# A change to a kernel

A Trainium2 kernel in Tile. Each change is traced through the code before it is run; then its result is given, and at the end why.

## The inputs

From the reference program:

~~~python
D_MODEL = 2048
BATCH = 1
SEQ = 512
DEPTH = 2
GRID_W = 64
CTX_LEN = 256
EPS = 1e-6
ROPE_BASE = 10000.0
CHUNK = 64
Q_BLOCK = 128
RET_HEADS = 4
RET_HD = 128
D_RET = RET_HEADS * RET_HD
GDN_HEADS = 4
GDN_HD = 128
D_GDN = GDN_HEADS * GDN_HD
GDN_CONV = 5
MLA_HEADS = 8
MLA_NOPE = 128
MLA_ROPE = 64
MLA_VD = 128
MLA_Q_RANK = 768
MLA_KV_RANK = 512
D_MLA = MLA_HEADS * MLA_VD
MLA_SCALE = (MLA_NOPE + MLA_ROPE) ** -0.5
D_MIX = D_RET + D_GDN + D_MLA
IN_SPLITS = (D_RET, D_RET, D_RET, D_RET,
             D_GDN, D_GDN, D_GDN, D_GDN, 2 * GDN_HEADS, 2 * GDN_HEADS,
             MLA_Q_RANK, MLA_KV_RANK, MLA_ROPE, D_MLA)
D_IN = sum(IN_SPLITS)
kernel_name = 'hybrid_ret_gdn_mla_prefix_dit'
_drawn_inputs = setup_inputs
def setup_inputs(seed: int = 0) -> dict:
    key = jax.random.key(seed)
    ks = jax.random.split(key, 20)
    f32 = jnp.float32
    def normal(k, shape, scale):
        return jax.random.normal(k, shape, f32) * scale
    def gain(k, shape):
        return 1.0 + 0.02 * jax.random.normal(k, shape, f32)
    base_decay = jnp.log(1.0 - 2.0 ** (-5.0 - jnp.arange(RET_HEADS, dtype=f32)))
    ret_log_decay = base_decay * jnp.exp(0.1 * jax.random.normal(ks[8], (DEPTH, 2, RET_HEADS), f32))
    dt = jnp.exp(jax.random.uniform(ks[10], (DEPTH, 2, GDN_HEADS), f32, math.log(1e-3), math.log(1e-1)))
    gdn_dt_bias = dt + jnp.log(-jnp.expm1(-dt))
    gdn_a_log = jnp.log(jax.random.uniform(ks[11], (DEPTH, 2, GDN_HEADS), f32, 1.0, 16.0))
    return {
        'x': normal(ks[0], (BATCH, SEQ, D_MODEL), 1.0),
        'c': normal(ks[1], (BATCH, D_MODEL), 1.0),
        'ctx': normal(ks[2], (BATCH, CTX_LEN, D_MODEL), 1.0),
        'c_ctx': normal(ks[3], (D_MODEL,), 1.0),
        'ada_w': normal(ks[4], (DEPTH, D_MODEL, 3 * D_MODEL), 0.5 * D_MODEL ** -0.5),
        'ada_b': normal(ks[5], (DEPTH, 3 * D_MODEL), 0.02),
        'norm_w': gain(ks[6], (DEPTH, D_MODEL)),
        'w_in': normal(ks[7], (DEPTH, D_MODEL, D_IN), D_MODEL ** -0.5),
        'ret_log_decay': ret_log_decay,
        'ret_norm_w': gain(ks[9], (DEPTH, RET_HD)),
        'gdn_conv_w': normal(ks[12], (DEPTH, GDN_CONV, 3 * D_GDN), GDN_CONV ** -0.5),
        'gdn_a_log': gdn_a_log,
        'gdn_dt_bias': gdn_dt_bias,
        'gdn_norm_w': gain(ks[13], (DEPTH, GDN_HD)),
        'mla_q_norm_w': gain(ks[14], (DEPTH, MLA_Q_RANK)),
        'mla_w_qb': normal(ks[15], (DEPTH, MLA_Q_RANK, MLA_HEADS * (MLA_NOPE + MLA_ROPE)), MLA_Q_RANK ** -0.5),
        'mla_kv_norm_w': gain(ks[16], (DEPTH, MLA_KV_RANK)),
        'mla_w_kvb': normal(ks[17], (DEPTH, MLA_KV_RANK, MLA_HEADS * (MLA_NOPE + MLA_VD)), MLA_KV_RANK ** -0.5),
        'w_out': normal(ks[18], (DEPTH, D_MIX, D_MODEL), D_MIX ** -0.5),
        'final_norm_w': gain(ks[19], (D_MODEL,)),
    }
def setup_inputs(seed=0):
    import zlib
    import numpy as np
    out = dict(_drawn_inputs(seed))
    spreads = {}
    factors = {'ada_b': 2.975,
     'norm_w': 8.0,
     'ret_norm_w': 8.0,
     'gdn_norm_w': 8.0,
     'mla_q_norm_w': 8.0,
     'mla_w_qb': 4.093,
     'mla_kv_norm_w': 8.0,
     'final_norm_w': 2.916}
    for name, (base, spread) in spreads.items():
        noise = np.random.default_rng([zlib.crc32(name.encode()), seed]).standard_normal(out[name].shape)
        drawn = base * np.exp(spread * noise) if base else spread * noise
        out[name] = __import__('jax').numpy.asarray(drawn.astype(out[name].dtype))
    for name, factor in factors.items():
        out[name] = (out[name] * factor).astype(out[name].dtype)
    return out
~~~

## The kernel

This version passes the check below. Parts that the changes do not touch are left out, as marked.

~~~python
import math
from contextlib import ExitStack
import numpy as np
import concourse.bass as bass
import concourse.tile as tile
from concourse import mybir
from concourse._compat import with_exitstack
F32 = mybir.dt.float32
F32R = mybir.dt.float32r
F16 = mybir.dt.float16
AF = mybir.ActivationFunctionType
ALU = mybir.AluOpType
# ... lines 13 to 15 left out
P = 128
DM = 2048
NL = 512
NX = 256
NT = NL + NX
DEPTH = 2
KD = DM // P
EPS = 1e-6
GRID_W = 64
ROPE_BASE = 10000.0
HD = 128
C_RET = 0
C_GDN = 2048
C_AB = 4096
C_CQ = 4112
C_CKV = 4880
C_KR = 5392
C_MG = 5456
NCH = 6
NLEV = 7
LOW = 20000
def _rope_tables(dim):
    rows = NL // GRID_W
    row = np.repeat(np.arange(rows), GRID_W).astype(np.float32)
    col = np.tile(np.arange(GRID_W), rows).astype(np.float32)
    q = dim // 4
# ... lines 42 to 78 stand in the diff
    blocks.append(sel)
    cst = np.concatenate(blocks, axis=1).astype(np.float32)
# ... lines 81 to 88 left out
    rope = np.concatenate([cos_r, sin_r], axis=1).astype(np.float32)
    ropem = np.concatenate([np.tile(cos_m, (2, 1)), np.tile(sin_m, (2, 1))], axis=1).astype(np.float32)
# ... lines 91 to 101 left out
):
    nc = tc.nc
    V, S, G, T = nc.vector, nc.scalar, nc.gpsimd, nc.tensor
    dma = nc.sync.dma_start
# ... lines 106 to 111 stand in the diff
        return ps.tile([P, 512], F32, name=name, tag="z", bufs=3)
    def pm(name="m"):
        return ps.tile([P, 1024], F32, name=name, tag="m", bufs=2)
    def pc(name="ch"):
# ... lines 116 to 130 stand in the diff
    V.memset(one1, 1.0)
    ident16 = const.tile([P, P], F16, name="ident16")
    V.tensor_copy(ident16, ident)
# ... lines 134 to 176 stand in the diff
        raw = wp.tile([P, 8, P], F32, name="raw", tag="raw", bufs=2)
        for ap, c0, ncol in segs:
            dma(out=raw[:, :n, c0:c0 + ncol],
                in_=ap[k0 * P:(k0 + n) * P].rearrange("(k p) c -> p k c", p=P))
        out_ = []
        for q0 in range(0, n, 4):
            q = min(4, n - q0)
            wh = wp.tile([P, 4, P], F32R, name="wh", tag="wh", bufs=3)
            wl = wp.tile([P, 4, P], F32R, name="wl", tag="wl", bufs=3)
            split(wh[:, :q, :m], wl[:, :q, :m], raw[:, q0:q0 + q, :m])
            out_ += [(wh[:, j, :m], wl[:, j, :m]) for j in range(q)]
        return out_
    def pmm(ws, xs, k0, nk, m, zl, zc):
        for j, (wh, wl) in enumerate(ws):
            k = k0 + j
            xh, xl = xs[k]
            for w, xx, first, last in ((wh, xh, True, False), (wh, xl, False, False), (wl, xh, False, True)):
                st, sp = first and k == 0, last and k == nk - 1
                T.matmul(zl[:m], lhsT=w, rhs=xx[:, NX:], start=st, stop=sp)
                if zc is not None:
                    T.matmul(zc[:m, :NX], lhsT=w, rhs=xx[:, :NX], start=st, stop=sp)
    def proj(segs, xs, m, need_ctx, ticks=False):
        nk = len(xs)
        zl = pz("zl")
        zc = pz("zc") if need_ctx else None
        for k0 in range(0, nk, 8):
            n = min(8, nk - k0)
            pmm(load_w(segs, k0, n, m), xs, k0, nk, m, zl, zc)
# ... lines 205 to 220 stand in the diff
            S.activation(out=dst[:m, 0:NX], in_=zc[:m, :NX], func=AF.Copy, scale=scale)
    def rsqrt(v, y, t):
        S.activation(out=y, in_=v, func=AF.Ln)
        S.activation(out=y, in_=y, func=AF.Exp, scale=-0.5)
        S.activation(out=t, in_=y, func=AF.Square)
        V.tensor_tensor(out=t, in0=t, in1=v, op=ALU.mult)
        V.tensor_scalar(out=t, in0=t, scalar1=-0.5, scalar2=1.5, op0=ALU.mult, op1=ALU.add)
        V.tensor_tensor(out=v, in0=y, in1=t, op=ALU.mult)
    def colsum(sq, lo):
        m = pm("ss")
        T.matmul(m[:, :NL], lhsT=ones, rhs=sq[:, NX:NT], start=True, stop=True)
# ... lines 232 to 238 stand in the diff
            V.tensor_scalar(out=v[:, :NX], in0=m[:, NL:NT], scalar1=inv, scalar2=EPS, op0=ALU.mult, op1=ALU.add)
        rsqrt(v[:, lo:NT], y[:, lo:NT], t[:, lo:NT])
        return v
    def sigmoid(e, src):
        S.activation(out=e, in_=src, func=AF.Abs)
        S.activation(out=e, in_=e, func=AF.Exp, scale=-1.0)
        S.activation(out=e, in_=e, func=AF.Ln, bias=one1[:e.shape[0]])
        V.scalar_tensor_tensor(out=e, in0=src, scalar=0.0, in1=e, op0=ALU.min, op1=ALU.subtract)
        S.activation(out=e, in_=e, func=AF.Exp)
    def silu_mul(dst, src, e):
        sigmoid(e, src)
        V.tensor_tensor(out=dst, in0=src, in1=e, op=ALU.mult)
    gate_d = [[dr.tile([P, NT], F32, name=f"gate_d{l}_{j}") for j in range(16)] for l in range(DEPTH)]
    mix_d = [[dr.tile([P, NT], F32, name=f"mix_d{l}_{j}") for j in range(16)] for l in range(DEPTH)]
    x_d = [[dr.tile([P, NT], F32, name=f"x_d{l}_{j}") for j in range(KD)] for l in range(DEPTH)]
    cq_d = [[dr.tile([P, NT], F32, name=f"cq_d{l}_{j}") for j in range(10)] for l in range(DEPTH)]
    rs_d = [[dr.tile([P, NT], F32, name=f"rs_d{l}_{j}") for j in range(2)] for l in range(DEPTH)]
    kr_d = [dr.tile([64, NT], F32, name=f"kr_d{l}") for l in range(DEPTH)]
    cs32 = const.tile([P, KD, 32], F32, name="cs32")
# ... lines 258 to 268 stand in the diff
            T.matmul(q[:, 2 * j:2 * j + 2], lhsT=e[:, j * P:(j + 1) * P], rhs=sel, start=True, stop=True)
        V.tensor_tensor(out=ada_t[l][:, n0:n0 + n, :],
                        in0=q[:, :2 * n].rearrange("p (a b) -> p a b", b=2),
                        in1=par[l, 0][:, n0:n0 + n].unsqueeze(2).to_broadcast([P, n, 2]), op=ALU.add)
        if 16 <= n0 < 32:
            k0 = n0 - 16
            V.tensor_scalar(out=s1[l][:, k0:k0 + n, :], in0=ada_t[l][:, n0:n0 + n, :],
                            scalar1=1.0, scalar2=None, op0=ALU.add)
            V.tensor_tensor(out=s1[l][:, k0:k0 + n, :], in0=s1[l][:, k0:k0 + n, :],
                            in1=par[l, 0][:, 48 + k0:48 + k0 + n].unsqueeze(2).to_broadcast([P, n, 2]), op=ALU.mult)
# ... lines 279 to 292 stand in the diff
        dma(out=raw, in_=ada_w[l, qd * 512:(qd + 1) * 512, s * 256:(s + 1) * 256].rearrange("(k p) c -> p k c", p=P))
        z = pz("ada")
        for g in range(4):
# ... lines 296 to 326 stand in the diff
        hh, hl = lslot(f"hh{k}"), lslot(f"hl{k}")
# ... lines 328 to 385 stand in the diff
                zl, zc = proj_in(l, (c0), hs, lo_ctx)
                z, e = ev("gz"), ev("ge")
# ... lines 388 to 391 left out
            accs = {}
            def latent(c0, j, need_ctx):
                kind = 0 if j < 6 else 1
                zl, zc = proj_in(l, (c0), hs, need_ctx)
                e = ev("ce")
# ... lines 397 to 415 stand in the diff
                dma(out=g[:, lo:NT], in_=gate_d[l][j][:, lo:])
                V.tensor_tensor(out=o[:, lo:], in0=o[:, lo:], in1=g[:, lo:NT], op=ALU.mult)
                dma(out=mix_d[l][j][:, lo:], in_=o[:, lo:])
            def kr_ab():
                zl, zc = proj_in(l, C_KR, hs, True)
# ... lines 421 to 466 left out
            def conv_in(dst, c0, grp, need_ctx):
# ... lines 468 to 482 left out
                e = mk("ce")
                silu_mul(dst[:, lo:NT], y[:, lo:NT], e[:, lo:NT])
# ... lines 485 to 491 stand in the diff
                g, be, gcol, egl, ekd, nbe = gs
                qT = pt("qT")
                qlo = NX if last else 0
# ... lines 495 to 513 left out
                for d in range(2):
# ... lines 515 to 534 left out
                    m = pm("qkp")
                    for n in qch:
# ... lines 537 to 543 stand in the diff
                        T.matmul(m[:, sl], lhsT=kT[:, sl], rhs=kT[:, sl], start=True, stop=True)
                    for n in range(NCH):
# ... lines 546 to 585 left out
                    for _ in range(2):
                        m = pm("rp")
# ... lines 588 to 594 stand in the diff
                            sl = slice(n * P, (n + 1) * P)
                            T.matmul(m[:, sl], lhsT=X[:, sl], rhs=R[:, sl], start=True, stop=True)
# ... lines 597 to 601 left out
                    for n in order:
                        sl = slice(n * P, (n + 1) * P)
                        p_ = pc("chain")
                        if St is None:
# ... lines 606 to 626 stand in the diff
                                V.scalar_tensor_tensor(out=S2, in0=St, scalar=egl[:, n, cl:cl + 1],
                                                       in1=p_[:, 2 * P:3 * P], op0=ALU.mult, op1=ALU.add)
# ... lines 629 to 639 left out
            def ret_head(h):
                qlo = NX if last else 0
                pq = []
                for which in range(2):
                    need = which == 1 or not last
                    lo = 0 if need else NX
# ... lines 646 to 657 stand in the diff
                    split(hi[:, lo:], lo_[:, lo:], z[:, lo:])
                    pq.append((hi, lo_))
                (qh, ql), (kh, kl) = pq
                zl, zc = proj_in(l, (C_RET + 1024 + h * P), hs, True)
# ... lines 662 to 664 left out
                for n in range(NCH):
                    T.transpose(m[:, n * P:(n + 1) * P], z[:, n * P:(n + 1) * P], ident)
                vh, vl = pt("vh", F32R), pt("vl", F32R)
# ... lines 668 to 674 stand in the diff
                    V.tensor_scalar(out=tb[:, o:o + 448], in0=dl[:, :448], scalar1=0.0, scalar2=la, op0=ALU.max, op1=ALU.mult)
# ... lines 676 to 718 left out
            fill = [lambda j=j: gate(C_RET + 1536 + j * P, j) for j in range(4)]
# ... lines 720 to 749 stand in the diff
            for j in range(10):
                kind = 0 if j < 6 else 1
# ... lines 752 to 756 left out
                hi, lo_ = lslot("ch"), lslot("cl")
                split(hi[:, lo:], lo_[:, lo:], t[:, lo:])
# ... lines 759 to 775 stand in the diff
            ropes = {}
            def up(h):
                if h % 2 == 0:
                    segs = [(wq[:, (h + e) * 192 + 128:(h + e) * 192 + 192], 64 * e, 64) for e in range(2)]
                    zl, zc = proj(segs, cq, P, not last)
# ... lines 781 to 788 stand in the diff
                for seg, xs, need in ((wq[:, h * 192:h * 192 + P], cq, not last), (wkv[:, h * 256:h * 256 + P], ckv, True),
                                      (wkv[:, h * 256 + P:h * 256 + 2 * P], ckv, True)):
                    zl, zc = proj([(seg, 0, P)], xs, P, need)
# ... lines 792 to 815 left out
            def softmax(src, dst):
                mx, sm_, rc = sm("mx", [P, 1]), sm("sm_", [P, 1]), sm("rc", [P, 1])
                V.tensor_reduce(out=mx, in_=src, op=ALU.max, axis=AX.X)
                V.tensor_scalar(out=mx, in0=mx, scalar1=-SC, scalar2=None, op0=ALU.mult)
                S.activation(out=dst, in_=src, func=AF.Exp, bias=mx, scale=SC, accum_out=sm_)
                V.reciprocal(rc, sm_)
# ... lines 822 to 835 stand in the diff
                for j in range(NCH):
                    so = 512 + j * P if j < 2 else (j - 2) * P
# ... lines 838 to 845 stand in the diff
                        T.matmul(acc, lhsT=a[:, sl], rhs=b, start=j == 0 and n == 0, stop=j == NCH - 1 and n == 2)
                V.tensor_tensor(out=res[:, NX:], in0=acc, in1=g[:, NX:], op=ALU.mult)
                if not last:
# ... lines 849 to 855 stand in the diff
                    for j in range(2):
# ... lines 857 to 864 stand in the diff
                        sl = slice(j * P, (j + 1) * P)
                        js = slice(256 * j, 256 * j + 256)
# ... lines 867 to 925 stand in the diff
_OUTS = [((1, 512, 2048), 'float32')]
def kernel(**inputs):
# ... lines 928 to 935 left out
    for name, a in feed.items():
        arrays[f"in_{name}_dram"] = a
        args.append(nc.dram_tensor(f"in_{name}_dram", a.shape, _mybir.dt.from_np(a.dtype), kind="ExternalInput").ap())
    for i, (shape, dtype) in enumerate(_OUTS):
        dt = _mybir.dt.from_np(np.dtype(dtype))
        args.append(nc.dram_tensor(f"out_{i}_dram", shape, dt, kind="ExternalOutput").ap())
# ... lines 942 to 946 left out
~~~

## The check

Each version is built for the chip and then run in the instruction-level simulator with its race detector on. The run must end, and the outputs must be finite and agree with the reference within bounds. A version can fail by a data race, a semaphore race, a deadlock, NaN or inf, wrong values, a read of memory that it has not written, or a refusal by the build. The simulator fills memory that was never written with NaN and refuses most reads of bytes that still belong to an earlier tile. Tile gives a tile its slot at its first write; tiles of one tag take their slots in the order in which the code first writes them, while other ready work may be reordered; a deadlock over slots is found when the kernel is built. The race detector takes semaphore waits and drains, with what follows from them, as order. Queue order serves between TensorE's matmuls and transposes, except in the row-tile case below; on another engine it does not order a compute instruction's write after an earlier compute instruction's read, whatever the distance. It also counts as data races, when nothing orders them, two engines on one PSUM bank and 32-partition quadrant, reads included; two matmuls from different row tiles of one tiling mode into one bank and quadrant; and two Pool instructions in which different Q7 cores both read or both write the same 16 partitions, the cores being counted from each operand's start partition. A wait on an engine's compute instruction covers its earlier compute instructions. Most reads of SBUF or PSUM bytes last written under another tensor's name are refused, padding included.

## Change 1, to the kernel above

~~~diff
--- before.py
+++ after.py
@@ -42,37 +42,27 @@
     inv = (np.float32(ROPE_BASE) ** (-np.arange(q, dtype=np.float32) / np.float32(q))).astype(np.float32)
     cos = np.zeros((dim, NL), np.float32)
     sin = np.zeros((dim, NL), np.float32)
-    perm = np.zeros((dim, dim), np.float32)
     for half, pos in enumerate((row, col)):
         ang = inv[:, None] * pos[None, :]
         for part in range(2):
             o = half * 2 * q + part * q
             cos[o:o + q] = np.cos(ang)
-            sin[o:o + q] = np.sin(ang)
-        o = half * 2 * q
-        for j in range(q):
-            perm[o + q + j, o + j] = -1.0
-            perm[o + j, o + q + j] = 1.0
-    return cos, sin, perm
+            sin[o:o + q] = np.sin(ang) * (1.0 if part else -1.0)
+    return cos, sin
 def _consts():
     i = np.arange(P)
     r, c = i[:, None], i[None, :]
     big = np.float32(1e30)
     blocks = [np.eye(P)]
-    cos_r, sin_r, perm_r = _rope_tables(HD)
-    cos_m, sin_m, perm_m = _rope_tables(64)
-    blocks.append(perm_r)
-    pm = np.zeros((P, P))
-    pm[:64, :64] = perm_m
-    pm[64:, 64:] = perm_m
-    blocks.append(pm)
+    cos_r, sin_r = _rope_tables(HD)
+    cos_m, sin_m = _rope_tables(64)
     blocks.append((r <= c) * 1.0)
     blocks.append((r >= c) * 1.0)
     blocks.append(np.where(c >= r, 0.0, -big))
     blocks.append(np.where(c <= r, 0.0, -big))
     blocks.append(np.where(c < r, 0.0, big))
     blocks.append(np.where(c > r, 0.0, big))
-    sel = np.zeros((P, P))
+    sel = np.zeros((P, 2))
     for g in range(4):
         for j in range(2):
             sel[32 * g + j, j] = 1.0
@@ -106,6 +96,7 @@
     const = ctx.enter_context(tc.tile_pool(name="const", bufs=1))
     lp = ctx.enter_context(tc.tile_pool(name="lp", bufs=32))
     wp = ctx.enter_context(tc.tile_pool(name="wp", bufs=2))
+    wk = ctx.enter_context(tc.tile_pool(name="wk", bufs=1))
     ps = ctx.enter_context(tc.tile_pool(name="ps", bufs=1, space=PSUM))
     dr = ctx.enter_context(tc.tile_pool(name="dr", bufs=1, space=DRAM))
     def pz(name="z"):
@@ -116,15 +107,28 @@
         return ps.tile([P, 512], F32, name=name, tag="ch", bufs=1)
     def lslot(name):
         return lp.tile([P, NT], F32R, name=name, tag="L")
+    BUFS = {"t": 4, "ev": 3, "p": 6, "d": 4, "xr": 1, "lacc": 1}
+    def w_(tag, name, dt=F32):
+        return wk.tile([P, NT], dt, name=name, tag=tag, bufs=BUFS[tag])
+    mk = lambda name: w_("t", name)
+    ev = lambda name: w_("ev", name)
+    def abuf(name, n):
+        return wk.tile([P, 1024], F32, name=name, tag="a", bufs=1)[:, :n]
+    def hbuf(name, n, dt):
+        t = wk.tile([P, 2048 // mybir.dt.size(dt)], dt, name=name, tag="h", bufs=5)
+        return t[:, :n]
+    XTAGS = ["ev"] * 3 + ["a", "xr", "lacc"] + ["d"] * 4 + ["p"] * 6
+    def xtile(k):
+        return abuf(f"xt{k}", NT) if XTAGS[k] == "a" else w_(XTAGS[k], f"xt{k}")
     S.preload_act_table_set("natural_log_exp_and_others")
-    cst = const.tile([P, 10 * P], F32, name="cst")
+    cst = const.tile([P, 7 * P + 2], F32, name="cst")
     dma(out=cst, in_=k_cst)
     blk = lambda j: cst[:, j * P:(j + 1) * P]
-    ident, rot_r, rot_m = blk(0), blk(1), blk(2)
-    gmask = (blk(3), blk(4))
-    neg_t = (blk(5), blk(6))
-    pos_s = (blk(7), blk(8))
-    sel = cst[:, 9 * P:9 * P + 2]
+    ident = blk(0)
+    gmask = (blk(1), blk(2))
+    neg_t = (blk(3), blk(4))
+    pos_s = (blk(5), blk(6))
+    sel = cst[:, 7 * P:7 * P + 2]
     ones = const.tile([P, P], F32, name="ones")
     V.memset(ones, 1.0)
     one1 = const.tile([P, 1], F32, name="one1")
@@ -134,43 +138,37 @@
     lev16 = const.tile([P, 2, NLEV, P], F16, name="lev16")
     def bc_rows(name, src, n):
         t = const.tile([P, n], F32, name=name)
-        dma(out=t, in_=src.partition_broadcast(P))
+        G.dma_start(out=t, in_=src.partition_broadcast(P))
         return t
     ld_b = bc_rows("ld_b", ret_log_decay.rearrange("l d h -> (l d h)"), 16)
     al_b = bc_rows("al_b", gdn_a_log.rearrange("l d h -> (l d h)"), 16)
     dt_b = bc_rows("dt_b", gdn_dt_bias.rearrange("l d h -> (l d h)"), 16)
     ngx = const.tile([P, 16], F32, name="ngx")
-    S.activation(out=ngx, in_=al_b, func=AF.Exp)
-    V.tensor_scalar(out=ngx, in0=ngx, scalar1=-1.0, scalar2=None, op0=ALU.mult)
     par = {}
-    def load_params(pool):
-        rows = lambda ap: ap.rearrange("(n p) -> n p", p=P)
-        for l in range(DEPTH):
-            for half in range(2):
-                st = pool.tile([P, P], F32, name="pst", tag="pst", bufs=1)
-                V.memset(st, 0.0)
-                if half == 0:
-                    dma(out=st[0:48], in_=rows(ada_b[l]))
-                    dma(out=st[48:64], in_=rows(norm_w[l]))
-                    dma(out=st[64:80], in_=rows(final_norm_w))
-                    dma(out=st[80:96], in_=rows(c[0]))
-                    dma(out=st[96:112], in_=rows(c_ctx))
-                else:
-                    for j in range(5):
-                        dma(out=st[12 * j:12 * j + 12], in_=rows(gdn_conv_w[l, j]))
-                    dma(out=st[60:66], in_=rows(mla_q_norm_w[l]))
-                    dma(out=st[66:70], in_=rows(mla_kv_norm_w[l]))
-                    dma(out=st[70:71], in_=rows(ret_norm_w[l]))
-                    dma(out=st[71:72], in_=rows(gdn_norm_w[l]))
-                p_ = pc("pst_ps")
-                T.transpose(p_[:, :P], st, ident)
-                d = const.tile([P, P], F32, name=f"par{l}{half}")
-                V.tensor_copy(d, p_[:, :P])
-                par[l, half] = d
+    rows = lambda ap: ap.rearrange("(n p) -> n p", p=P)
+    def col_params(parts, n, name):
+        st = mk("pst")
+        V.memset(st[:, :P], 0.0)
+        o = 0
+        for ap in parts:
+            r = ap.shape[0] // P
+            G.dma_start(out=st[o:o + r, :P], in_=rows(ap))
+            o += r
+        p_ = pz("pst_ps")
+        T.transpose(p_[:, :P], st[:, :P], ident)
+        d = const.tile([P, n], F32, name=name)
+        V.tensor_copy(d, p_[:, :n])
+        return d
+    def load_params(l):
+        par[l, 0] = col_params([ada_b[l], norm_w[l], final_norm_w], 80, f"par{l}0")
+        par[l, 1] = col_params([gdn_conv_w[l, j] for j in range(5)] +
+                               [mla_q_norm_w[l], mla_kv_norm_w[l], ret_norm_w[l], gdn_norm_w[l]], 72, f"par{l}1")
     def split(hi, lo, src):
         S.copy(hi, src)
         V.tensor_tensor(out=lo, in0=src, in1=hi.bitcast(F32), op=ALU.subtract)
-    def load_w(segs, k0, n, m):
+    def load_w(segs, k0, n, m, first=True):
+        if not first:
+            return load_w_(segs, k0, n, m)
         with tc.high_priority():
             return load_w_(segs, k0, n, m)
     def load_w_(segs, k0, n, m):
@@ -205,16 +203,29 @@
             if ticks:
                 tick()
         return zl, zc
-    first_segs = [[(w_in[0][:, C_KR:C_KR + 64], 0, 64), (w_in[0][:, C_AB:C_AB + 16], 64, 16)],
-                  [(w_in[0][:, C_GDN:C_GDN + P], 0, P)], [(w_in[0][:, C_GDN + 512:C_GDN + 512 + P], 0, P)]]
+    FIRST = (C_KR, C_GDN, C_GDN + 512)
     ready = {}
+    def in_segs(l, c0):
+        if c0 == C_KR:
+            return [(w_in[l][:, C_KR:C_KR + 64], 0, 64), (w_in[l][:, C_AB:C_AB + 16], 64, 16)], 80
+        return [(w_in[l][:, c0:c0 + P], 0, P)], P
+    def first_groups(l, produce):
+        hs = []
+        za, zb = pm("f1"), pm("f2")
+        zs = [(pz("zl"), pz("zc")), (za[:, :512], za[:, 512:] if l < DEPTH - 1 else None), (zb[:, :512], zb[:, 512:])]
+        for qd in range(4):
+            hs += produce(qd)
+            for c0, (zl, zc) in zip(FIRST, zs):
+                segs, m = in_segs(l, c0)
+                pmm(load_w(segs, 4 * qd, 4, m, False), hs, 4 * qd, KD, m, zl, zc)
+        for c0, z in zip(FIRST, zs):
+            ready[l, c0] = z
+        return hs
     def proj_in(l, c0, hs, need_ctx):
-        if l == 0 and c0 in ready:
-            return ready.pop(c0)
-        if c0 == C_KR:
-            segs = [(w_in[l][:, C_KR:C_KR + 64], 0, 64), (w_in[l][:, C_AB:C_AB + 16], 64, 16)]
-            return proj(segs, hs, 80, need_ctx, True)
-        return proj([(w_in[l][:, c0:c0 + P], 0, P)], hs, P, need_ctx, True)
+        if (l, c0) in ready:
+            return ready.pop((l, c0))
+        segs, m = in_segs(l, c0)
+        return proj(segs, hs, m, need_ctx, True)
     def evac(dst, zl, zc, m=P, scale=1.0):
         S.activation(out=dst[:m, NX:NT], in_=zl[:m], func=AF.Copy, scale=scale)
         if zc is not None:
@@ -232,7 +243,7 @@
         if lo == 0:
             T.matmul(m[:, NL:NT], lhsT=ones, rhs=sq[:, :NX], start=True, stop=True)
         return m
-    def rstd_from(m, mk, lo, inv):
+    def rstd_from(m, lo, inv):
         v, y, t = mk("rv"), mk("ry"), mk("rt")
         V.tensor_scalar(out=v[:, NX:NT], in0=m[:, :NL], scalar1=inv, scalar2=EPS, op0=ALU.mult, op1=ALU.add)
         if lo == 0:
@@ -258,11 +269,11 @@
     ada_t = [const.tile([P, 48, 2], F32, name=f"ada_t{l}") for l in range(DEPTH)]
     s1 = [const.tile([P, KD, 2], F32, name=f"s1_{l}") for l in range(DEPTH)]
     def prep_c():
-        sil = const.tile([P, 32], F32, name="sil")
-        silu_mul(sil, par[0, 0][:, 80:112], const.tile([P, 32], F32, name="sile"))
+        cc = col_params([c[0], c_ctx], 32, "cc")
+        silu_mul(cc, cc, mk("sile")[:, :32])
         V.memset(cs32, 0.0)
         for j in range(2):
-            V.tensor_copy(cs32[:, :, j], sil[:, 16 * j:16 * j + 16])
+            V.tensor_copy(cs32[:, :, j], cc[:, 16 * j:16 * j + 16])
     def ada_finish(l, n0, n, e, alloc):
         q = alloc("ada_q")
         for j in range(n):
@@ -279,14 +290,14 @@
     def ada_early(l, s):
         z = pc("ada")
         for k in range(KD):
-            raw = lp.tile([P, 512], F32, name="araw", tag="L")
+            raw = hbuf("araw", 512, F32)
             dma(out=raw, in_=ada_w[l, k * P:(k + 1) * P, s * 512:(s + 1) * 512])
             g = k % 4
             T.matmul(z[32 * g:32 * g + 32], lhsT=cs32[:, k, :], rhs=raw,
                      start=k < 4, stop=k >= 12, tile_position=(0, 32 * g))
-        e = lp.tile([P, 512], F32, name="ada_e", tag="L")
-        S.copy(e, z)
-        ada_finish(l, 4 * s, 4, e, pc)
+        e = mk("ada_e")
+        S.copy(e[:, :512], z)
+        ada_finish(l, 4 * s, 4, e, pz)
     ada_state = {}
     def ada_quad(l, s, qd):
         raw = wp.tile([P, 4, 256], F32, name="araw", tag="raw", bufs=2)
@@ -296,31 +307,31 @@
             T.matmul(z[32 * g:32 * g + 32, :256], lhsT=cs32[:, 4 * qd + g, :], rhs=raw[:, g, :],
                      start=True, stop=True, tile_position=(0, 32 * g))
         if qd == 0:
-            ada_state[0] = wp.tile([P, 256], F32, name="ada_e", tag="ada_e", bufs=1)
+            ada_state[0] = wp.tile([P, 256], F32, name="ada_e", tag="ada_e", bufs=2)
             S.copy(ada_state[0], z[:, :256])
         else:
             e = ada_state[0]
             V.tensor_tensor(out=e, in0=e, in1=z[:, :256], op=ALU.add)
         if qd == 3:
-            ada_finish(l, 2 * s, 2, ada_state[0], pz)
+            ada_state[1] = (l, 2 * s, 2, ada_state[0], pz)
     ada_jobs = iter([(0, s, q) for s in range(16, 24) for q in range(4)] +
                     [(1, s, q) for s in range(24) for q in range(4)])
     def tick():
+        if 1 in ada_state:
+            ada_finish(*ada_state.pop(1))
         j = next(ada_jobs, None)
         if j:
             ada_quad(*j)
-    def xtags(pool):
-        return lambda name: pool.tile([P, NT], F32, name=name, tag="xt", bufs=4)
-    def sq_acc(acc, first, src, lo, mk):
+    def sq_acc(acc, first, src, lo):
         if first:
             S.activation(out=acc[:, lo:NT], in_=src, func=AF.Square)
         else:
             t = mk("sq")
             S.activation(out=t[:, lo:NT], in_=src, func=AF.Square)
             V.tensor_tensor(out=acc[:, lo:NT], in0=acc[:, lo:NT], in1=t[:, lo:NT], op=ALU.add)
-    def make_h(l, k, xt, rstd, mk):
+    def make_h(l, k, xk, rstd):
         t = mk("hx")
-        V.tensor_tensor(out=t, in0=xt[:, k, :], in1=rstd, op=ALU.mult)
+        V.tensor_tensor(out=t, in0=xk, in1=rstd, op=ALU.mult)
         for a, b, j in ((NX, NT, 0), (0, NX, 1)):
             S.activation(out=t[:, a:b], in_=t[:, a:b], func=AF.Identity,
                          scale=s1[l][:, k, j:j + 1], bias=ada_t[l][:, k, j:j + 1])
@@ -328,58 +339,51 @@
         split(hh, hl, t)
         return hh, hl
     def start():
-        with tc.tile_pool(name="xp0", bufs=1) as xp:
-            mk = xtags(xp)
-            load_params(xp)
-            prep_c()
-            for o in range(0, 2 * NLEV * P, 768):
-                w = min(768, 2 * NLEV * P - o)
-                lv = mk("lv")
-                dma(out=lv[:, :w], in_=k_lev[:, o:o + w])
-                V.tensor_copy(lev16.rearrange("p a b c -> p (a b c)")[:, o:o + w], lv[:, :w])
-            xt = xp.tile([P, KD, NT], F32, name="xt_all")
-            acc = xp.tile([P, NT], F32, name="acc")
-            for qd in range(4):
-                for i in range(NCH):
-                    src = ctxt[0, i * P:(i + 1) * P] if i < 2 else x[0, (i - 2) * P:(i - 1) * P]
-                    n = mk("xn")
-                    dma(out=n[:, :512], in_=src[:, qd * 512:(qd + 1) * 512])
-                    m = pm("xtp")
-                    for j in range(4):
-                        T.transpose(m[:, j * P:(j + 1) * P], n[:, j * P:(j + 1) * P], ident)
-                    V.tensor_copy(xt[:, 4 * qd:4 * qd + 4, i * P:(i + 1) * P],
-                                  m[:, :512].rearrange("p (a b) -> p a b", b=P))
-            for k in range(KD):
-                sq_acc(acc, k == 0, xt[:, k, :], 0, mk)
-            rstd = rstd_from(colsum(acc, 0), mk, 0, 1.0 / DM)
-            hs = []
-            za, zb = pm("f1"), pm("f2")
-            zs = [(pz("zl"), pz("zc")), (za[:, :512], za[:, 512:]), (zb[:, :512], zb[:, 512:])]
-            for qd in range(4):
-                ada_early(0, qd)
-                ada_early(0, 4 + qd)
-                for k in range(4 * qd, 4 * qd + 4):
-                    hs.append(make_h(0, k, xt, rstd, mk))
-                for gi, (zl, zc) in enumerate(zs):
-                    m = 80 if gi == 0 else P
-                    pmm(load_w(first_segs[gi], 4 * qd, 4, m), hs, 4 * qd, KD, m, zl, zc)
-            for c0, z in zip((C_KR, C_GDN, C_GDN + 512), zs):
-                ready[c0] = z
-            for k in range(KD):
-                dma(out=x_d[0][k], in_=xt[:, k, :])
+        prep_c()
+        load_params(0)
+        xn = []
+        for qd in range(4):
+            for i in range(NCH):
+                src = ctxt[0, i * P:(i + 1) * P] if i < 2 else x[0, (i - 2) * P:(i - 1) * P]
+                n = lp.tile([P, 512], F32, name="xn", tag="L")
+                dma(out=n, in_=src[:, qd * 512:(qd + 1) * 512])
+                xn.append(n)
+        xt = []
+        acc = mk("acc")
+        for k in range(KD):
+            m = pm("xtp")
+            for i in range(NCH):
+                T.transpose(m[:, i * P:(i + 1) * P], xn[6 * (k // 4) + i][:, (k % 4) * P:(k % 4 + 1) * P], ident)
+            t = xtile(k)
+            V.tensor_copy(t, m[:, :NT])
+            xt.append(t)
+            sq_acc(acc, k == 0, t, 0)
+        rstd = rstd_from(colsum(acc, 0), 0, 1.0 / DM)
+        def produce(qd):
+            ada_early(0, qd)
+            ada_early(0, 4 + qd)
+            return [make_h(0, k, xt[k], rstd) for k in range(4 * qd, 4 * qd + 4)]
+        hs = first_groups(0, produce)
+        for k in range(KD):
+            dma(out=x_d[0][k], in_=xt[k])
+        for o in range(0, 2 * NLEV * P, 768):
+            w = min(768, 2 * NLEV * P - o)
+            lv = mk("lv")
+            dma(out=lv[:, :w], in_=k_lev[:, o:o + w])
+            V.tensor_copy(lev16.rearrange("p a b c -> p (a b c)")[:, o:o + w], lv[:, :w])
+        S.activation(out=ngx, in_=al_b, func=AF.Exp)
+        V.tensor_scalar(out=ngx, in0=ngx, scalar1=-1.0, scalar2=None, op0=ALU.mult)
+        load_params(1)
         return hs
     def phase_a(l, hs):
         last = l == DEPTH - 1
         parB = par[l, 1]
-        with tc.tile_pool(name=f"g{l}", bufs=1) as gp:
-            mk = lambda name: gp.tile([P, NT], F32, name=name, tag="t", bufs=4)
-            ev = lambda name: gp.tile([P, NT], F32, name=name, tag="ev", bufs=3)
-            pt = lambda name, dt=F32: gp.tile([P, NT], dt, name=name, tag="p", bufs=6)
-            dt_ = lambda name, dt=F32: gp.tile([P, NT], dt, name=name, tag="d", bufs=4)
-            at_ = lambda name: gp.tile([P, 896], F32, name=name, tag="a", bufs=1)
-            xr_ = lambda name, dt: gp.tile([P, NT], dt, name=name, tag="xr", bufs=1)
-            h16 = lambda name: gp.tile([P, NT], F16, name=name, tag="h", bufs=6)
-            sm = lambda name, shape: gp.tile(shape, F32, name=name)
+        if True:
+            pt = lambda name, dt=F32: w_("p", name, dt)
+            dt_ = lambda name, dt=F32: w_("d", name, dt)
+            xr_ = lambda name, dt: w_("xr", name, dt)
+            h16 = lambda name: hbuf(name, NT, F16)
+            sm = lambda name, shape: wk.tile(shape, F32, name=name, tag=name, bufs=1)
             c6 = lambda ap: ap[:, :NT].rearrange("p (n c) -> p n c", c=P)
             def gate(c0, j):
                 lo_ctx = not last
@@ -397,19 +401,19 @@
                 lo = 0 if need_ctx else NX
                 evac(e, zl, zc)
                 if kind not in accs:
-                    accs[kind] = gp.tile([P, NT], F32, name="lacc", tag="lacc", bufs=1)
-                    sq_acc(accs[kind], True, e[:, lo:], lo, mk)
+                    accs[kind] = w_("lacc", "lacc")
+                    sq_acc(accs[kind], True, e[:, lo:], lo)
                 else:
-                    sq_acc(accs[kind], False, e[:, lo:], lo, mk)
+                    sq_acc(accs[kind], False, e[:, lo:], lo)
                 dma(out=cq_d[l][j][:, lo:], in_=e[:, lo:])
                 if j == 5 or j == 9:
                     n = 768 if kind == 0 else 512
-                    r = rstd_from(colsum(accs[kind], lo), mk, lo, 1.0 / n)
+                    r = rstd_from(colsum(accs[kind], lo), lo, 1.0 / n)
                     dma(out=rs_d[l][kind][:, lo:], in_=r[:, lo:NT])
             def out_norm(o, lo, wcol, j):
                 sq = mk("osq")
                 S.activation(out=sq[:, lo:NT], in_=o[:, lo:], func=AF.Square)
-                r = rstd_from(colsum(sq, lo), mk, lo, 1.0 / HD)
+                r = rstd_from(colsum(sq, lo), lo, 1.0 / HD)
                 V.scalar_tensor_tensor(out=o[:, lo:], in0=o[:, lo:], scalar=wcol, in1=r[:, lo:NT],
                                        op0=ALU.mult, op1=ALU.mult)
                 g = mk("og")
@@ -485,7 +489,7 @@
             def l2(dst, lo, scale):
                 sq = mk("lsq")
                 S.activation(out=sq[:, lo:NT], in_=dst[:, lo:], func=AF.Square)
-                r = rstd_from(colsum(sq, lo), mk, lo, 1.0)
+                r = rstd_from(colsum(sq, lo), lo, 1.0)
                 V.scalar_tensor_tensor(out=dst[:, lo:], in0=dst[:, lo:], scalar=scale, in1=r[:, lo:NT],
                                        op0=ALU.mult, op1=ALU.mult)
             def gdn_head(h, gs):
@@ -537,7 +541,7 @@
                         sl = slice(n * P, (n + 1) * P)
                         T.matmul(m[:, sl], lhsT=kT[:, sl], rhs=qT[:, sl], start=True, stop=True)
                     V.tensor_tensor(out=att[:, qlo:], in0=m[:, qlo:NT], in1=et[:, qlo:NT], op=ALU.mult)
-                    A = at_("A")
+                    A = abuf("A", NT)
                     m = pm("kkp")
                     for n in range(NCH):
                         sl = slice(n * P, (n + 1) * P)
@@ -588,7 +592,7 @@
                         for n in range(NCH):
                             sl = slice(n * P, (n + 1) * P)
                             T.matmul(m[:, sl], lhsT=A[:, sl], rhs=Xt[:, sl], start=True, stop=True)
-                        R = gp.tile([P, NT], F32R, name="R", tag="t", bufs=4)
+                        R = w_("t", "R", F32R)
                         V.tensor_tensor(out=c6(R), in0=bc(ident), in1=c6(m), op=ALU.subtract)
                         m = pm("xrp")
                         for n in range(NCH):
@@ -606,21 +610,21 @@
                             r = vn[:, sl]
                         else:
                             T.matmul(p_[:, 0:P], lhsT=kT[:, sl], rhs=St, start=True, stop=True)
-                            r = gp.tile([P, P], F32, name="r", tag="sr", bufs=2)
+                            r = wk.tile([P, P], F32, name="r", tag="sr", bufs=1)
                             V.scalar_tensor_tensor(out=r, in0=p_[:, 0:P], scalar=nbe[:, n, cl:cl + 1],
                                                    in1=vn[:, sl], op0=ALU.mult, op1=ALU.add)
                         T.matmul(p_[:, P:2 * P], lhsT=Xt[:, sl], rhs=r, start=True, stop=True)
                         if n != order[-1]:
-                            vd = gp.tile([P, P], F32, name="vd", tag="svd", bufs=2)
+                            vd = wk.tile([P, P], F32, name="vd", tag="svd", bufs=1)
                             V.tensor_scalar(out=vd, in0=p_[:, P:2 * P], scalar1=ekd[:, n, cl:cl + 1], scalar2=None,
                                             op0=ALU.mult)
                             vnew = None
                         if n in qch:
-                            vnew = gp.tile([P, P], F32, name="vnew", tag="svn", bufs=2)
+                            vnew = wk.tile([P, P], F32, name="vnew", tag="svn", bufs=1)
                             S.copy(vnew, p_[:, P:2 * P])
                         if n != order[-1]:
                             T.matmul(p_[:, 2 * P:3 * P], lhsT=kn[:, sl], rhs=vd, start=True, stop=True)
-                            S2 = gp.tile([P, P], F32, name="St", tag="ss", bufs=2)
+                            S2 = wk.tile([P, P], F32, name="St", tag="ss", bufs=2)
                             if St is None:
                                 V.tensor_copy(S2, p_[:, 2 * P:3 * P])
                             else:
@@ -646,12 +650,12 @@
                     zl, zc = proj_in(l, (C_RET + 512 * which + h * P), hs, need)
                     z = ev("rz")
                     evac(z, zl, zc, scale=1.0 if which == 0 else HD ** -0.5)
-                    m = pm("rot")
-                    T.matmul(m[:, :NL], lhsT=rot_r, rhs=z[:, NX:], start=True, stop=True)
-                    t, ct = mk("rs"), mk("rc")
+                    r, t, ct = mk("rr"), mk("rs"), mk("rc")
+                    for b in range(4):
+                        dma(out=r[32 * b:32 * b + 32, :NL], in_=z[32 * (b ^ 1):32 * (b ^ 1) + 32, NX:])
                     dma(out=t[:, :NL], in_=k_rope[:, NL:])
                     dma(out=ct[:, :NL], in_=k_rope[:, :NL])
-                    V.tensor_tensor(out=t[:, :NL], in0=m[:, :NL], in1=t[:, :NL], op=ALU.mult)
+                    V.tensor_tensor(out=t[:, :NL], in0=r[:, :NL], in1=t[:, :NL], op=ALU.mult)
                     V.tensor_tensor(out=z[:, NX:], in0=z[:, NX:], in1=ct[:, :NL], op=ALU.mult)
                     V.tensor_tensor(out=z[:, NX:], in0=z[:, NX:], in1=t[:, :NL], op=ALU.add)
                     hi, lo_ = pt("rh", F32R), pt("rl", F32R)
@@ -668,7 +672,7 @@
                 split(vh, vl, m[:, :NT])
                 la = ld_b[:, 8 * l + h:8 * l + h + 1]
                 lb = ld_b[:, 8 * l + 4 + h:8 * l + 4 + h + 1]
-                tb, tb2 = at_("tb"), xr_("tb2", F32)
+                tb, tb2 = abuf("tb", 896), xr_("tb2", F32)
                 for o in (0, 448):
                     dl, t2 = mk("dl"), mk("t2")
                     dma(out=dl[:, :448], in_=k_delta[:, o:o + 448])
@@ -720,30 +724,25 @@
             fill += [lambda j=j: latent(C_CQ + j * P, j, not last) for j in range(6)]
             fill += [lambda j=j: latent(C_CKV + j * P, 6 + j, True) for j in range(4)]
             fill += [lambda j=j: gate(C_MG + j * P, 8 + j) for j in range(8)]
+            nf = [6, 6, 5, 5]
             for h in range(4):
                 gdn_head(h, gs)
-                for f in fill[4 * h:4 * h + 4]:
-                    f()
-            for f in fill[16:18]:
-                f()
-            for h in range(4):
+                for _ in range(nf[h]):
+                    fill.pop(0)()
                 ret_head(h)
-                for f in fill[18 + h:19 + h]:
-                    f()
     def phase_b(l):
         last = l == DEPTH - 1
         parB = par[l, 1]
         qlo = NX if last else 0
         SC = (128 + 64) ** -0.5
-        with tc.tile_pool(name=f"m{l}", bufs=1) as mp:
-            mk = lambda name: mp.tile([P, NT], F32, name=name, tag="t", bufs=4)
-            sm = lambda name, shape: mp.tile(shape, F32, name=name, tag=name, bufs=4)
-            rope = mp.tile([P, 2 * NL], F32, name="ropem")
+        if True:
+            sm = lambda name, shape: wk.tile(shape, F32, name=name, tag=name, bufs=4)
+            rope = abuf("ropem", 2 * NL)
             dma(out=rope, in_=k_ropem)
             rs = []
             for j in range(2):
                 lo = qlo if j == 0 else 0
-                t = mp.tile([P, NT], F32, name=f"rs{j}", tag="p_", bufs=8)
+                t = w_("p", f"rs{j}")
                 dma(out=t[:, lo:], in_=rs_d[l][j][:, lo:])
                 rs.append(t)
             cs = []
@@ -759,17 +758,17 @@
                 cs.append((hi, lo_))
             cq, ckv = cs[:6], cs[6:]
             def rope_apply(z):
-                m = pm("rotm")
-                T.matmul(m[:, :NL], lhsT=rot_m, rhs=z[:, NX:], start=True, stop=True)
-                t = mk("rt")
-                V.tensor_tensor(out=t[:, :NL], in0=m[:, :NL], in1=rope[:, NL:], op=ALU.mult)
+                r = mk("rt")
+                for b in range(8):
+                    dma(out=r[16 * b:16 * b + 16, :NL], in_=z[16 * (b ^ 1):16 * (b ^ 1) + 16, NX:])
+                V.tensor_tensor(out=r[:, :NL], in0=r[:, :NL], in1=rope[:, NL:], op=ALU.mult)
                 V.tensor_tensor(out=z[:, NX:], in0=z[:, NX:], in1=rope[:, :NL], op=ALU.mult)
-                V.tensor_tensor(out=z[:, NX:], in0=z[:, NX:], in1=t[:, :NL], op=ALU.add)
+                V.tensor_tensor(out=z[:, NX:], in0=z[:, NX:], in1=r[:, :NL], op=ALU.add)
             z = mk("krz")
             dma(out=z[0:64], in_=kr_d[l])
             dma(out=z[64:128], in_=kr_d[l])
             rope_apply(z)
-            krh, krl = mp.tile([P, NT], F32R, name="krh"), mp.tile([P, NT], F32R, name="krl")
+            krh, krl = w_("xr", "krh", F32R), w_("lacc", "krl", F32R)
             split(krh, krl, z)
             wq, wkv = mla_w_qb[l], mla_w_kvb[l]
             heads = {}
@@ -781,8 +780,8 @@
                     z = mk("qrz")
                     evac(z, zl, zc)
                     rope_apply(z)
-                    a = mp.tile([P, NT], F32R, name="qrh", tag="qrh", bufs=2)
-                    b = mp.tile([P, NT], F32R, name="qrl", tag="qrl", bufs=2)
+                    a = w_("d", "qrh", F32R)
+                    b = w_("d", "qrl", F32R)
                     split(a[:, qlo:], b[:, qlo:], z[:, qlo:])
                     ropes[h // 2] = (a, b)
                 r = []
@@ -822,14 +821,14 @@
                 V.tensor_scalar(out=dst, in0=dst, scalar1=rc, scalar2=None, op0=ALU.mult)
             def attend(h):
                 _, _, (vh, vl) = heads[h]
-                g = mk("g")
+                g = ev("g")
                 dma(out=g[:, qlo:], in_=gate_d[l][8 + h][:, qlo:])
-                res = mk("res")
+                res = ev("res")
                 pts = []
                 for i in range(4):
                     m = pm("sc")
                     scores(h, slice(NX + i * P, NX + (i + 1) * P), NT, m, 0)
-                    p_ = mp.tile([P, NT], F32, name="p_", tag="p_", bufs=8)
+                    p_ = w_("p", "p_")
                     softmax(m[:, :NT], p_)
                     pts.append(p_)
                 acc = pc("oacc")
@@ -838,8 +837,8 @@
                     z = pz("ptp")
                     for i in range(4):
                         T.transpose(z[:, i * P:(i + 1) * P], pts[i][:, so:so + P], ident)
-                    th = mp.tile([P, NL], F32R, name="th", tag="th", bufs=3)
-                    tl = mp.tile([P, NL], F32R, name="tl", tag="tl", bufs=3)
+                    th = hbuf("th", NL, F32R)
+                    tl = hbuf("tl", NL, F32R)
                     split(th, tl, z)
                     sl = slice(j * P, (j + 1) * P)
                     for n, (a, b) in enumerate(((vh, th), (vh, tl), (vl, th))):
@@ -849,7 +848,7 @@
                     m = pm("scc")
                     for i in range(2):
                         scores(h, slice(i * P, (i + 1) * P), 256, m, 512 * i)
-                    p_ = mp.tile([P, NT], F32, name="pc_", tag="p_", bufs=8)
+                    p_ = w_("p", "pc_")
                     for i in range(2):
                         softmax(m[:, 512 * i:512 * i + 256], p_[:, 256 * i:256 * i + 256])
                     z = pz("ptc")
@@ -857,8 +856,8 @@
                         for i in range(2):
                             T.transpose(z[:, 256 * j + i * P:256 * j + (i + 1) * P],
                                         p_[:, 256 * i + j * P:256 * i + (j + 1) * P], ident)
-                    th = mp.tile([P, NL], F32R, name="th", tag="th", bufs=3)
-                    tl = mp.tile([P, NL], F32R, name="tl", tag="tl", bufs=3)
+                    th = hbuf("th", NL, F32R)
+                    tl = hbuf("tl", NL, F32R)
                     split(th, tl, z)
                     acc = pc("oacc")
                     for j in range(2):
@@ -867,59 +866,77 @@
                         for n, (a, b) in enumerate(((vh, th), (vh, tl), (vl, th))):
                             T.matmul(acc[:, :NX], lhsT=a[:, sl], rhs=b[:, js], start=j == 0 and n == 0, stop=j == 1 and n == 2)
                     V.tensor_tensor(out=res[:, :NX], in0=acc[:, :NX], in1=g[:, :NX], op=ALU.mult)
-                dma(out=mix_d[l][8 + h][:, qlo:], in_=res[:, qlo:])
+                if h < 7:
+                    dma(out=mix_d[l][8 + h][:, qlo:], in_=res[:, qlo:])
+                return res
             up(0)
             for h in range(8):
-                attend(h)
+                res = attend(h)
                 if h < 7:
                     up(h + 1)
-    def phase_c(l):
+            return res
+    def phase_c(l, res):
         last = l == DEPTH - 1
         lo = NX if last else 0
-        with tc.tile_pool(name=f"x{l}", bufs=1) as xp:
-            mk = xtags(xp)
-            ms = []
-            for j in range(16):
+        ms = []
+        for j in range(16):
+            if j < 15:
                 t = mk("mx")
                 dma(out=t[:, lo:], in_=mix_d[l][j][:, lo:])
-                hi, lo_ = lslot("mh"), lslot("ml")
-                split(hi[:, lo:], lo_[:, lo:], t[:, lo:])
-                ms.append((hi, lo_))
-            xt = xp.tile([P, KD, NT], F32, name="xt_all")
-            acc = xp.tile([P, NT], F32, name="acc")
-            for k in range(KD):
-                xo = mk("xo")
-                dma(out=xo[:, lo:], in_=x_d[l][k][:, lo:])
-                zl, zc = proj([(w_out[l][:, k * P:(k + 1) * P], 0, P)], ms, P, not last)
-                V.scalar_tensor_tensor(out=xt[:, k, NX:], in0=zl, scalar=ada_t[l][:, 32 + k, 0:1], in1=xo[:, NX:],
-                                       op0=ALU.mult, op1=ALU.add)
-                if not last:
-                    V.scalar_tensor_tensor(out=xt[:, k, :NX], in0=zc[:, :NX], scalar=ada_t[l][:, 32 + k, 1:2],
-                                           in1=xo[:, :NX], op0=ALU.mult, op1=ALU.add)
-                    dma(out=x_d[l + 1][k], in_=xt[:, k, :])
-                sq_acc(acc, k == 0, xt[:, k, lo:], lo, mk)
-            rstd = rstd_from(colsum(acc, lo), mk, lo, 1.0 / DM)
+            else:
+                t = res
+            hi, lo_ = lslot("mh"), lslot("ml")
+            split(hi[:, lo:], lo_[:, lo:], t[:, lo:])
+            ms.append((hi, lo_))
+        acc = mk("acc")
+        xt = []
+        nat = {}
+        for k in range(KD):
+            xo = mk("xo")
+            dma(out=xo[:, lo:], in_=x_d[l][k][:, lo:])
+            zl, zc = proj([(w_out[l][:, k * P:(k + 1) * P], 0, P)], ms, P, not last)
+            xk = xo if last else xtile(k)
+            V.scalar_tensor_tensor(out=xk[:, NX:], in0=zl, scalar=ada_t[l][:, 32 + k, 0:1], in1=xo[:, NX:],
+                                   op0=ALU.mult, op1=ALU.add)
             if not last:
-                return [make_h(l + 1, k, xt, rstd, mk) for k in range(KD)]
-            for k in range(KD):
-                V.scalar_tensor_tensor(out=xt[:, k, NX:], in0=xt[:, k, NX:], scalar=par[0, 0][:, 64 + k:65 + k],
-                                       in1=rstd[:, NX:], op0=ALU.mult, op1=ALU.mult)
-            for i in range(4):
-                for qd in range(4):
-                    z = pz("fo")
-                    for j in range(4):
-                        T.transpose(z[:, j * P:(j + 1) * P], xt[:, 4 * qd + j, NX + i * P:NX + (i + 1) * P], ident)
-                    o = mk("fo")
-                    if qd % 2:
-                        S.copy(o[:, :512], z)
-                    else:
-                        V.tensor_copy(o[:, :512], z)
-                    dma(out=out[0, i * P:(i + 1) * P, qd * 512:(qd + 1) * 512], in_=o[:, :512])
+                V.scalar_tensor_tensor(out=xk[:, :NX], in0=zc[:, :NX], scalar=ada_t[l][:, 32 + k, 1:2],
+                                       in1=xo[:, :NX], op0=ALU.mult, op1=ALU.add)
+                dma(out=x_d[l + 1][k], in_=xk)
+                xt.append(xk)
+            sq_acc(acc, k == 0, xk[:, lo:], lo)
+            if last:
+                S.activation(out=xk[:, NX:], in_=xk[:, NX:], func=AF.Copy, scale=par[0, 0][:, 64 + k:65 + k])
+                z = pm("fo")
+                for i in range(4):
+                    T.transpose(z[:, i * P:(i + 1) * P], xk[:, NX + i * P:NX + (i + 1) * P], ident)
+                for i in range(4):
+                    if k % 6 == 0:
+                        nat[i, k // 6] = w_(("p", "p", "d")[k // 6] if i < 3 or k // 6 == 2 else ("ev", "ev")[k // 6],
+                                            f"nat{i}_{k // 6}")
+                    o = nat[i, k // 6][:, (k % 6) * P:(k % 6 + 1) * P]
+                    (V.tensor_copy if i % 2 else S.copy)(o, z[:, i * P:(i + 1) * P])
+        if not last:
+            rstd = rstd_from(colsum(acc, lo), lo, 1.0 / DM)
+            return first_groups(l + 1, lambda qd: [make_h(l + 1, k, xt[k], rstd) for k in range(4 * qd, 4 * qd + 4)])
+        m = pm("fs")
+        for i in range(4):
+            T.matmul(m[:, i:i + 1], lhsT=acc[:, NX + i * P:NX + (i + 1) * P], rhs=ones[:, 0:1], start=True, stop=True)
+        v, y, t = (wk.tile([P, 4], F32, name=n, tag=n, bufs=1) for n in ("fv", "fy", "ft"))
+        V.tensor_scalar(out=v, in0=m[:, :4], scalar1=1.0 / DM, scalar2=EPS, op0=ALU.mult, op1=ALU.add)
+        rsqrt(v, y, t)
+        for i in range(4):
+            for g in range(3):
+                n = min(6, KD - 6 * g) * P
+                o = nat[i, g][:, :n]
+                if (3 * i + g) % 2:
+                    S.activation(out=o, in_=o, func=AF.Copy, scale=v[:, i:i + 1])
+                else:
+                    V.tensor_scalar(out=o, in0=o, scalar1=v[:, i:i + 1], scalar2=None, op0=ALU.mult)
+                dma(out=out[0, i * P:(i + 1) * P, g * 768:g * 768 + n], in_=o)
     hs = start()
     for l in range(DEPTH):
         phase_a(l, hs)
-        phase_b(l)
-        hs = phase_c(l)
+        hs = phase_c(l, phase_b(l))
 _INS = ['x', 'c', 'ctx', 'c_ctx', 'ada_w', 'ada_b', 'norm_w', 'w_in', 'ret_log_decay', 'ret_norm_w',
         'gdn_conv_w', 'gdn_a_log', 'gdn_dt_bias', 'gdn_norm_w', 'mla_q_norm_w', 'mla_w_qb',
         'mla_kv_norm_w', 'mla_w_kvb', 'w_out', 'final_norm_w']
~~~

### Trace

1. Hunks in order.
 - Rope tables lose `perm` and put the sign in `sin`; `cst` becomes 7·128+2 columns.
 - Pool `wk` is added with tags t4, ev3, p6, d4, xr1, lacc1, a1 and h5, together with `xtile`.
 - Parameters load through `col_params` (tags t and z) by Pool DMAs.
 - `first_groups` and `in_segs` replace `first_segs`, now for both layers; `load_w` gains `first`.
 - `prep_c`, `ada_early` and `ada_quad`/`tick` change: `ada_finish` moves to the following tick, and `ada_e` gets two slots.
 - `start` is rewritten with `xn` in tag L.
 - Phase A gets shared tags, rotation by DMA, and `nf` with ret heads interleaved.
 - Phase B gets shared tags, a DMA rotation, and a returned `res`.
 - Phase C streams the last layer through `nat` and scales at the end.

2. Rope. With HD=128, q=32. Row `o+j` of part 0 needs −x[o+32+j]·sin and part 1 needs +x[o+j]·sin. `sin * (1.0 if part else -1.0)` supplies the sign, and `z[32 * (b ^ 1):...]` supplies the partner. For 64, q=16 and eight 16-row blocks cover the doubled tile. `r[:, :NL]` is fully written under its own name before V multiplies it. Closed.

3. `col_params`. 48+16+16=80; 5·12+6+4+1+1=72; 16+16=32. `V.memset(st[:, :P], 0.0)` covers all that the transpose reads. The final-norm columns remain 64..79, which `par[0, 0][:, 64 + k:65 + k]` uses. `cc` is multiplied in place only after the sigmoid has read it. Closed.

4. `start` slots. `xn` takes 24 of 32 L slots. The transpose for k=0 reads entries 0..5, k=7 reads 6..11, and k=15 reads 18..23; all 24 are finished with before the last `hh`. Tag t holds `acc`, then `rv`, `ry`, `rt`: four slots for four bufs. `xtile` takes ev 3, a, xr, lacc, d 4, p 6 = 16 tiles for 16 k. Nothing in `start` asks for those tags otherwise, so no cycle appears.

5. PSUM in `first_groups`. `zl`, `zc` hold two of three z slots and `f1`, `f2` hold both m slots. During later `produce` calls, `ada_early` takes the ch slot and `ada_finish` the third z slot; `make_h` takes none. `colsum` wrote m earlier, before `f1`'s first write. `load_params(1)` also uses the third z slot. Each z pair lies in its own banks. Closed.

6. The delayed finish. Could a consumer of `ada_t` run before the pending finish? Old: `if qd == 3: ada_finish(...)` in the same tick. New: `ada_state[1] = (l, 2 * s, 2, ada_state[0], pz)`, emptied only by `if 1 in ada_state: ada_finish(*ada_state.pop(1))` in the next tick. Job list: layer 0 s=16..23 gives 32 jobs, then layer 1 s=0..23 gives 96. Layer 1's shift and scale columns 0..31 need s=0..15, so 64 jobs, the last being number 96.

7. Ticks in layer 0. `if ticks: tick()` stands inside the k0 loop; nk=16 gives two ticks per `proj`. Only `proj_in` passes True. Blocks per layer: columns 0..2047 give 16, 2048..4095 give 16, `C_KR` with `C_AB` one, `C_CQ` 6, `C_CKV` 4, `C_MG` 8: 51. `fill` holds 4+6+4+8=22 of these, and `nf` sums to 22, so none are dropped. Three are taken from `ready`, leaving 48 projections and 96 ticks. Phase B and phase C call `proj` with the default `ticks=False`; `start` calls no tick.

8. Run by hand. Tick 1 does job (0,16,0); tick 4 queues the finish for s=16, and tick 5 performs it. Tick 32 queues (0,23) and tick 33 finishes it. Tick 92 queues (1,14) and tick 93 finishes it. Tick 96 runs (1,15,3) and queues the finish for columns 30 and 31. No tick 97 happens in layer 0, and no flush stands at the end of `phase_a`, `phase_b` or `phase_c`.

9. The consumer. `phase_c(0)` calls `first_groups(l + 1, lambda qd: [make_h(l + 1, ...)` . For k=14, `make_h` reads `scale=s1[l][:, k, j:j + 1]` of layer 1. `s1[1][:, 14:16]` is written only by `ada_finish(1, 30, 2, ...)`, with k0 = 30−16 = 14. That call comes at the first tick of phase A of layer 1, later in the program than the read. No memset covers `s1`. Tile orders the later write behind the earlier read, so the read sees bytes never written, on every schedule. Before the change, tick 96 itself finished them: the same 96 sufficed exactly.

10. Reliance on omitted lines. Most of the gdn head and `conv_in` are omitted; the count takes each block as projected once through `proj_in`. A direct `tick()` in an omitted line would alter the count, but none is printed.

11. Remaining places. Phase B: `pts` take four of six p slots and `pc_` one; the two rope pairs fill d; `res` sits in ev and is split before `xtile(0)` writes ev. Last layer: `nat` takes p 6, d 4, ev 2. Column sums by `lhsT=acc` give one token per partition, matching `scale=v[:, i:i + 1]`, and group 2 is 512 wide. S and V readers of `z` share a bank, which Tile serialises; the Trainium skill's PSUM page requires separation by bank and quadrant. These close.

12. Space. L 98304, wk large tags 72704, wp 22528, chain tiles 2560, const about 12650: about 208750 bytes of the about 208 KiB that the SBUF page leaves. The small `sm` tiles are partly omitted, so the total cannot be completed; nothing printed exceeds it.

13. Weighing. The space margin is only possible trouble. The finish left pending after tick 96 is certain given the count. The forecast is a read of never-written `s1[1][:, 14:16]`, filled with NaN by the simulator, met first in `make_h(1, 14)`.

Verdict before the run: it reads memory that it has not written, or goes out of bounds (chance of passing: 13 in 100).

### Result

The version read memory that it had not written, or went out of bounds.

~~~text
RuntimeError: Attempt to read data for sbuf tensor s1_1_215 (id: 19) accessed memory that's uninitialized
~~~

## Trying a fix

Steps 8 and 9 found this fault: s1_1 in the message is `s1[1]`, read by `make_h` while columns 14 and 15 still await the finish queued at tick 96. The patch supplies that finish at the end of `phase_a`, ahead of `phase_c`, and leaves the delay inside `tick` alone.

~~~diff
--- before.py
+++ after.py
@@ -731,4 +731,6 @@
                     fill.pop(0)()
                 ret_head(h)
+            if 1 in ada_state:
+                ada_finish(*ada_state.pop(1))
     def phase_b(l):
         last = l == DEPTH - 1
~~~

After the last `ret_head` of layer 0 the entry (1, 30, 2) is finished, so all 16 column pairs of `s1[1]` and the matching `ada_t[1]` entries exist before `make_h`. The finish takes one z slot after the projections have let theirs go, and no new SBUF. In layer 1 job 128 comes at tick 32, so nothing is pending there. What remains is a second fault, a race or wrong values in phase C's last layer, which the early stop could have hidden. Chance of passing: 83 in 100.

The patched version passed the check.

The run confirms that nothing unwritten is read any more and that no second fault was hidden; the patched version was not run on a chip. The patch cures the fault. It gives up the delay for one finish only: the last of layer 0 no longer waits for a following tick. The same two lines just ahead of `first_groups` in `phase_c` would likely serve as well; no run tested that.

## Why change 1 failed

The rule is that a value must be written before the code reads it; it comes from the message and from the code's order, since Tile keeps a later write behind an earlier read and cannot supply the value. Before the change the tick of `qd == 3` called `ada_finish` itself, so exactly 96 ticks sufficed. A chip would scale by whatever those bytes held, so its values could be wrong (not run).

The trace in hindsight. The forecast was right, by the true cause, and the patched version bears it out: one flush after layer 0's last head was enough. Steps 6 to 9 decided it, and their counts hold: 51 less 3 is 48, times 2 is 96; 32 plus 64 is 96; 30 less 16 is column 14. Step 10 rested on left-out lines, since the gdn head's and `conv_in`'s projections are unseen; the message naming `s1_1` agrees with the count. The space doubt of step 12 is settled by the build reaching the simulator, which shows the tiles fit; the sum of about 208750 bytes recounts correctly.

To carry over. When a step is deferred to the next call of a periodic hook, count the calls up to the consumer: a schedule that fitted exactly now needs one call more, and the value may be read before anything writes it.
